# A change to a kernel

A Trainium2 kernel in Tile. Each change is traced through the code before it is run; then its result is given, and at the end why.

## The inputs

From the reference program:

~~~python
D_MODEL = 1024
BATCH = 1
SEQ = 256
DEPTH = 4
N_MIXERS = 3
N_META = 16
NORM_EPS = 1e-6
FOX_HEADS = 16
FOX_HEAD_DIM = D_MODEL // FOX_HEADS
FOX_Q_BLOCK = 128
FOX_IN = 4 * D_MODEL + FOX_HEADS
GLA_HEADS = 4
GLA_DK = D_MODEL // 2 // GLA_HEADS
GLA_DV = D_MODEL // GLA_HEADS
GLA_GATE_RANK = 16
GLA_GATE_NORMALIZER = 16.0
GLA_CHUNK = 64
GLA_QK = GLA_HEADS * GLA_DK
GLA_V = GLA_HEADS * GLA_DV
GLA_IN = 2 * GLA_QK + 2 * GLA_V + GLA_GATE_RANK
GDN_HEADS = 8
GDN_DK = 128
GDN_DV = 128
GDN_CONV = 4
GDN_CHUNK = 64
GDN_CONV_DIM = 2 * GDN_HEADS * GDN_DK + GDN_HEADS * GDN_DV
GDN_IN = GDN_CONV_DIM + GDN_HEADS * GDN_DV + 2 * GDN_HEADS
D_FF = ((-(-8 * D_MODEL // 3) + 255) // 256) * 256
N_FOX = (DEPTH + 2) // 3
N_GLA = (DEPTH + 1) // 3
N_GDN = DEPTH // 3
kernel_name = "fox_gla_gdn_interleaved_hybrid"
_drawn_inputs = setup_inputs
def setup_inputs(seed: int = 0) -> dict:
    key = jax.random.key(seed)
    ks = jax.random.split(key, 24)
    def nrm(k, shape, fan_in):
        return jax.random.normal(k, shape, jnp.float32) * (fan_in ** -0.5)
    def gain(k, shape):
        return 1.0 + 0.02 * jax.random.normal(k, shape, jnp.float32)
    dt = jnp.exp(jax.random.uniform(ks[20], (N_GDN, GDN_HEADS), jnp.float32, np.log(1e-3), np.log(1e-1)))
    return {
        "x": jax.random.normal(ks[0], (BATCH, SEQ, D_MODEL), jnp.float32),
        "meta_tokens": jax.random.normal(ks[1], (N_META, D_MODEL), jnp.float32),
        "norm_mix": gain(ks[2], (DEPTH, D_MODEL)),
        "norm_ffn": gain(ks[3], (DEPTH, D_MODEL)),
        "w_gate_up": nrm(ks[4], (DEPTH, D_MODEL, 2 * D_FF), D_MODEL),
        "w_down": nrm(ks[5], (DEPTH, D_FF, D_MODEL), D_FF),
        "fox_w_in": nrm(ks[6], (N_FOX, D_MODEL, FOX_IN), D_MODEL),
        "fox_b_f": 2.0 + 0.5 * jax.random.normal(ks[7], (N_FOX, FOX_HEADS), jnp.float32),
        "fox_q_gain": gain(ks[8], (N_FOX, FOX_HEAD_DIM)),
        "fox_k_gain": gain(ks[9], (N_FOX, FOX_HEAD_DIM)),
        "fox_w_out": nrm(ks[10], (N_FOX, D_MODEL, D_MODEL), D_MODEL),
        "gla_w_in": nrm(ks[11], (N_GLA, D_MODEL, GLA_IN), D_MODEL),
        "gla_w_alpha2": nrm(ks[12], (N_GLA, GLA_GATE_RANK, GLA_QK), GLA_GATE_RANK),
        "gla_b_alpha": 0.1 * jax.random.normal(ks[13], (N_GLA, GLA_QK), jnp.float32),
        "gla_o_gain": gain(ks[14], (N_GLA, GLA_DV)),
        "gla_w_out": nrm(ks[15], (N_GLA, GLA_V, D_MODEL), GLA_V),
        "gdn_w_in": nrm(ks[16], (N_GDN, D_MODEL, GDN_IN), D_MODEL),
        "gdn_conv_w": nrm(ks[17], (N_GDN, GDN_CONV, 1, GDN_CONV_DIM), GDN_CONV),
        "gdn_a_log": jnp.log(jax.random.uniform(ks[18], (N_GDN, GDN_HEADS), jnp.float32, 1.0, 16.0)),
        "gdn_dt_bias": dt + jnp.log(-jnp.expm1(-dt)),
        "gdn_o_gain": gain(ks[19], (N_GDN, GDN_DV)),
        "gdn_w_out": nrm(ks[21], (N_GDN, GDN_HEADS * GDN_DV, D_MODEL), GDN_HEADS * GDN_DV),
    }
def setup_inputs(seed=0):
    import zlib
    import numpy as np
    out = dict(_drawn_inputs(seed))
    spreads = {}
    factors = {'fox_q_gain': 7.305, 'fox_k_gain': 7.242, 'gla_o_gain': 4.715, 'gdn_o_gain': 7.16}
    for name, (base, spread) in spreads.items():
        noise = np.random.default_rng([zlib.crc32(name.encode()), seed]).standard_normal(out[name].shape)
        drawn = base * np.exp(spread * noise) if base else spread * noise
        out[name] = __import__('jax').numpy.asarray(drawn.astype(out[name].dtype))
    for name, factor in factors.items():
        out[name] = (out[name] * factor).astype(out[name].dtype)
    return out
~~~

## The kernel

This version passes the check below. Parts that the changes do not touch are left out, as marked.

~~~python
from contextlib import ExitStack
import numpy as np
import concourse.bass as bass
import concourse.tile as tile
from concourse import mybir
F32 = mybir.dt.float32
F32R = mybir.dt.float32r
I32 = mybir.dt.int32
AF = mybir.ActivationFunctionType
ALU = mybir.AluOpType
AX = mybir.AxisListType
PSUM = bass.MemoryType.PSUM
DM = 1024
NM = 16
T = 272
TP = 288
DFF = 2816
KD = DM // 128
KF = DFF // 128
EPS = 1e-6
TILES = ((0, 96), (96, 96), (192, 80))
BIG = 1e30
FOX_GROUP = 2
GLA_GROUP = 8
GLA_GATES = 6
GDN_KEYS = 5
GDN_FREE = 19
GDN_XC = 6
GDN_DECAYS = 4
GDN_ORDER = (
# ... lines 31 to 38 left out
OUT_WIDE = 6
KEPT = ("_const_", "_z_", "_wraw_", "_wsp_", "_ps_")
def _layers():
    return (("fox", 0), ("gla", 0), ("gdn", 0), ("fox", 1))
# ... lines 43 to 45 left out
    def cols(c0):
        blocks.append([(0, c0, 128)])
# ... lines 48 to 66 left out
def out_order(kind):
    if kind != "gdn":
        return [(i, k) for i in range(KD) for k in range(KD)]
    return [
        (i, k)
        for i0, i1 in ((0, OUT_WIDE), (OUT_WIDE, KD))
        for k0 in (0, KD // 2)
        for i in range(i0, i1)
        for k in range(k0, k0 + KD // 2)
    ]
# ... lines 77 to 93 left out
    def __init__(self):
        self.parts, self.at, self.n = [], {}, 0
    def add(self, name, a):
        a = np.asarray(a, np.float32)
        full = np.zeros((128, a.shape[1]), np.float32)
        full[: a.shape[0]] = a
        self.at[name] = (self.n, a.shape[1])
        self.n += a.shape[1]
        self.parts.append(full)
    def array(self):
        return np.ascontiguousarray(np.concatenate(self.parts, axis=1))
def col_tiles(v):
    return np.ascontiguousarray(np.asarray(v).reshape(-1, 128).T)
# ... lines 107 to 122 left out
def level_mask(n, m):
    s, t = np.arange(n)[:, None], np.arange(n)[None, :]
    return ((s // (2 * m) == t // (2 * m)) & (s % (2 * m) < m) & (t % (2 * m) >= m)).astype(np.float32)
def shape_consts():
    c = Cols()
    c.add("ident", np.eye(128))
    c.add("ones", np.full((128, 1), 1.0 / DM))
    strip = np.zeros((128, 270))
    strip[:64, 14] = 1.0 / 64
    strip[64:, 15] = 1.0 / 64
    strip[:, 142] = 1.0
    c.add("strip", strip)
    c.add("sel", np.tile(np.eye(32, 16), (4, 1)))
    return c
def fox_mask():
    out = np.zeros((96, 96 + 192 + 272), np.float32)
    at = 0
    for q0, n in TILES:
        w = q0 + n
        t, s = q0 + np.arange(n)[:, None], np.arange(w)[None, :]
        out[:n, at : at + w] = np.where(s > t, BIG, 0.0)
        at += w
    out2 = out.copy()
    out2[:80, :96] = out[16:96, :96]
    out2[80:, :96] = 0.0
    return np.concatenate([out, out2], axis=1)
def gla_masks():
    d = [np.eye(96)]
    for m in (1, 2, 4, 8, 16):
        f = level_mask(96, m).reshape(96, 96 // (2 * m), 2, m)[:, :, 1, :]
        d.append(f.reshape(96, 48))
    return np.concatenate(d, axis=1).astype(np.float32)
def gdn_masks():
    s = np.arange(96)[:, None]
    tri = np.where(s <= np.arange(96)[None, :], 0.0, -BIG)
    return np.concatenate([tri, -level_mask(96, 16).T], axis=1).astype(np.float32)
def resets():
    d = np.ones((128, 4, TP), np.float32)
    for t0, _ in TILES:
        d[:, :, t0] = 0.0
    return d.reshape(128, 4 * TP)
class Ev:
    def __init__(self):
        self.t = None
class Late:
    def __init__(self, at, ins, unit, aps):
        self.at, self.ins, self.unit = at, ins, unit
        self.after, self.marks = {ins.name}, {a.name for a in aps}
class Lane:
    def __init__(self, trunk, eng, fixed, per):
        self.trunk, self.eng, self.fixed, self.per = trunk, eng, fixed, per
        self.busy, self.table = [], ()
        self.order, self.wide, self.late, self.split, self.floor = [], False, [], 0.0, 0.0
    TABLES = {AF.Exp: (AF.Exp, AF.Tanh), AF.Ln: (AF.Ln,), AF.Tanh: (AF.Exp, AF.Tanh), AF.Silu: (AF.Silu, AF.Tanh)}
# ... lines 177 to 211 left out
        before = max([x for x in self.order if x[0] < at], default=None)
# ... lines 213 to 225 left out
        at = 0
        t = ready
        for at, (a, b) in enumerate(self.busy):
# ... lines 229 to 238 left out
    def __init__(self, at, z, evs, lo, done, most):
        self.at, self.nk, self.z, self.evs, self.lo, self.done, self.most = at, len(at), z, evs, lo, done, most
        self.left = list(range(self.nk))
        self.p = None
class Trunk:
    NBANK = 8
    OPEN = 3
    AHEAD = 2
    WBUFS = 3
    RAWS = 3
    LAT = 0.14
    TICK = 3.413
# ... lines 251 to 256 left out
        self.written, self.last, self.held = {}, {}, {}
# ... lines 258 to 266 left out
    def rank(self, t):
        self.tc.cur_priority = 1000 + int(t * 1000)
    def area(self, ap):
        row = ap.ap[0][0]
        lo = ap.offset % row
        p0 = ap.start_partition()
        return p0, p0 + ap.shape[0], lo, lo + 1 + sum((n - 1) * s for s, n in ap.ap[1:] if s > 0)
    def done_at(self, ap):
        t = 0.0 if any(n in ap.tensor.tag for n in KEPT) else self.epoch
        at = self.written.get(ap.name)
        if at:
            p0, p1, lo, hi = self.area(ap)
            for (a, b, c, d), w in at:
                if w > t and a < p1 and p0 < b and c < hi and lo < d:
                    t = w
        return t
    def touch(self, ap, t, write):
        name = ap.name
        self.last[name] = max(t, self.last.get(name, 0.0))
        if write:
            p0, p1, lo, hi = new = self.area(ap)
            at = self.written.setdefault(name, [])
            at[:] = [(o, w) for o, w in at if not (p0 <= o[0] and o[1] <= p1 and lo <= o[2] and o[3] <= hi)]
            at.append((new, t))
    def behind(self, ins, prev):
        info = mybir.DependencyInfo(mybir.DependencyClass.NoSync, mybir.DependencyReason.SCHED_ONLY)
        self.tc.add_manual_dep(ins, prev, info, reason="order")
    def new_pools(self):
        self.late, self.epoch = [], self.now
    def follow(self, ins, aps, before):
        self.late = [w for w in self.late if w.unit not in self.begun]
        if self.s.wide:
            for w in self.late:
                w.after.add(ins.name)
                w.marks.update(a.name for a in aps)
        elif self.late:
            marks = [a.name if a.tensor.tag.startswith(("ps_", "w_", "wh_", "wl_")) else a.tensor.tag for a in aps]
            for w in self.late:
                if before in w.after or any(m in w.marks for m in marks):
                    w.after.add(ins.name)
                    w.marks.update(marks)
    def load(self, out, in_, free=0.0):
        self.issued = max(self.issued, free) + 0.48
        self.rank(self.issued)
        ins = self.nc.sync.dma_start(out, in_)
        self.follow(ins.ins, [out], None)
        self.loaded = max(self.loaded, self.issued + 0.65) + max(0.2, out.free_size() * out.shape[0] * 4 / 360e3)
        self.touch(out, self.loaded + 0.9, True)
    def pe(self, ins, cost, cols, aps, ready):
        if self.prev is not None:
# ... lines 317 to 325 left out
        self.now += cost if self.warm else 2 * cost
        self.touch(aps[0], self.now + 0.07, True)
    def mm(self, out, lhsT, rhs, start=True, stop=True, share=1.0):
        n = out.free_size()
        if lhsT.dtype == F32R:
            cost = max(0.1, n / 2400.0 + 0.003)
        else:
            n *= 4
            cost = max(0.07 + 0.0009 * lhsT.free_size(), n / 2400.0 + 0.003) * share
        ins = self.nc.tensor.matmul(out, lhsT, rhs, start=start, stop=stop)
        self.pe(ins, cost, n * rhs.shape[0] / 128, (out, lhsT, rhs), max(self.done_at(lhsT), self.done_at(rhs)) + self.LAT)
    def tr(self, out, in_):
        n = in_.shape[0]
        ins = self.nc.tensor.transpose(out, in_, self.con("ident")[:n, :n])
        self.pe(ins, 0.11, n, (out, in_), self.done_at(in_) + self.LAT)
    def go(self, gen):
        self.tasks.append([self.now, self.seq, gen, None])
        self.seq += 1
    def set(self, ev, *aps):
        ev.t = max([self.now] + [self.done_at(a) + self.LAT for a in aps])
    def bank(self):
        while not self.room(1):
            yield 0.1
        return self.take()
    def bankn(self, n):
        while not self.room(n):
            yield 0.1
        return [self.take() for _ in range(n)]
    def room(self, n):
        self.freed = [t for t in self.freed if t > self.now]
        return self.banks + len(self.freed) + n <= self.NBANK
    def take(self):
        self.banks += 1
        p = self.psum.tile([128, 512], F32, tag="ps", name="ps")
        self.taken = [p.name] + self.taken[: 2 * self.NBANK]
        for w in self.late:
            if any(o in w.marks for o in self.taken[self.NBANK :]):
                w.marks.add(p.name)
        return p
    def free(self, p):
        self.banks -= 1
        self.freed.append(self.last[p.name] + self.LAT)
    def hold(self, name, n):
        while self.held.get(name, 0) >= n:
            yield 0.1
        self.held[name] = self.held.get(name, 0) + 1
    def drop(self, name):
        self.held[name] -= 1
    def turn(self):
        soon = []
        if not self.warm and self.step(soon):
            return True
        for t in self.tasks:
            at, ev = t[0], t[3]
# ... lines 380 to 388 left out
            except StopIteration:
                self.tasks.remove(t)
                return True
            t[0], t[3] = self.now, None
            if isinstance(r, Ev):
# ... lines 394 to 396 left out
            else:
                for a in r if isinstance(r, tuple) else (r,):
                    t[0] = max(t[0], self.done_at(a) + self.LAT)
            return True
        if self.step(soon):
            return True
        soon += [t for t in self.freed if t > self.now]
        if not soon:
            return False
        self.now = max(self.now, min(soon)) + 1e-6
        return True
    def step(self, soon):
        while True:
            oldest = self.oldest()
            for d in self.open:
                for k in d.left:
# ... lines 413 to 421 left out
                    self.block(d, k, u)
                    return True
            if not self.bg:
                return False
# ... lines 426 to 437 left out
    def oldest(self):
        while self.used.get(self.first, 0) == 8:
            del self.used[self.first]
            self.first += 1
        return self.first
    def when(self, d, k):
        ev = d.evs[k]
        if ev is not None and ev.t is None:
            return None
        u = d.at[k] // 8
        return max(ev.t if ev is not None else 0.0, self.units[u][2] if u in self.units else 0.0)
# ... lines 449 to 452 left out
        wh, wl, _ = self.units[u]
# ... lines 454 to 469 left out
    def make_unit(self):
        w = self.wraw.tile([128, 1024], F32, tag="w", name="w")
        slot = self.nunit % self.RAWS
        self.load(w, self.io["w"][self.nunit], self.read[slot])
        wh = self.wsp.tile([128, 1024], F32R, tag="wh", name="wh")
        wl = self.wsp.tile([128, 1024], F32R, tag="wl", name="wl")
        self.touch(wh, self.ended[self.nunit % self.WBUFS], True)
        self.s.wide = self.v.wide = True
        self.s.activation(wh, w, AF.Copy)
        self.v.tensor_sub(wl, w, wh)
# ... lines 480 to 482 left out
        self.nunit += 1
    def dense(self, z, evs, nk, done, lo=0, wait=True):
        at = range(self.nblock, self.nblock + nk)
        self.bg.append(Dense(at, z, evs, lo, self.after(self.rs_ev, done) if wait else done, self.OPEN))
        self.nblock += nk
    def after(self, ev, done):
        def f(p):
            yield ev
            yield from done(p)
        return f
    def drain(self, cond=None):
        while not (cond and cond()):
            if not self.turn():
                break
        if cond is None:
            assert not self.tasks and not self.bg and not self.open, (len(self.tasks), len(self.bg), self.banks, self.freed)
        else:
            assert cond(), (len(self.tasks), len(self.bg), self.banks, self.freed, self.now)
    def par(self, name, i=0, rows=128, n=1, base=0):
        at, _ = self.pcols.at[name]
        return self.par_t[base : base + rows, at + i : at + i + n]
    def con(self, name):
        at, n = self.ccols.at[name]
        return self.con_t[:, at : at + n]
    def rsqrt(self, pool, out, m, scale=1.0, rest=False):
        shp = [m.shape[0], m.shape[1]]
        v = self.v
        def t(n):
            return pool.tile(shp, F32, tag="rq" + n, name="rq" + n, bufs=1)
        yield from self.hold("rq", 1)
        y0, a, b = t("0"), t("1"), t("2")
        v.tensor_scalar(y0.bitcast(I32), m.bitcast(I32), -0.5, float(0x5F1FFFF9), ALU.mult, ALU.add)
        c = 0.703952253
        v.tensor_mul(a, y0, y0)
        v.tensor_mul(a, a, m)
        if rest:
            yield a
        v.scalar_tensor_tensor(y0, a, 2.38924456, y0, ALU.subtract, ALU.mult)
        v.tensor_mul(a, y0, y0)
        v.scalar_tensor_tensor(a, a, c * c, m, ALU.mult, ALU.mult)
        if rest:
            yield a
        v.scalar_tensor_tensor(b, a, 10.0 / 3.0, a, ALU.subtract, ALU.mult)
        v.tensor_scalar(b, b, 5.0, -0.375 * c * scale, ALU.add, ALU.mult)
        v.tensor_mul(out, b, y0)
        self.drop("rq")
    def parts(self, t):
        return [t[:, k] for k in range(t.shape[1])]
    def norm_part(self, k, gain):
        self.norm_z(k, gain)
        self.norm_sum(k)
    def norm_z(self, k, gain):
        h = self.h[:, k]
        if k == 0:
            self.new = [self.parts(self.zp.tile([128, KD, T], F32R, tag=n, name=n)) for n in ("zh", "zl")]
        zh, zl = self.new[0][k], self.new[1][k]
        g = self.par(gain, k)
        self.s.activation(zh, h, AF.Copy, scale=g)
        self.v.scalar_tensor_tensor(zl, h, g, zh, ALU.mult, ALU.subtract)
        self.set(self.z_ev[k], zl, zh)
    def norm_sum(self, k):
        sq = self.zp.tile([128, T], F32, tag="nsq", name="nsq", bufs=2)
        self.s.activation(sq, self.h[:, k], AF.Square)
        if k == 0:
            self.acc = sq
        else:
            acc = self.zp.tile([128, T], F32, tag="nacc", name="nacc", bufs=2)
            self.v.tensor_add(acc, self.acc, sq)
            self.acc = acc
    def norm_end(self):
        yield self.acc
        p = yield from self.bank()
        self.mm(p[:, :T], self.con("ones").to_broadcast([128, 128]), self.acc)
        self.v.tensor_scalar(self.ms, p[:, :T], EPS, None, ALU.add)
        self.free(p)
        yield from self.rsqrt(self.zp, self.rs, self.ms, rest=True)
        self.set(self.rs_ev)
    def next_norm(self):
        self.z_ev = [Ev() for _ in range(KD)]
        self.rs_ev = Ev()
        self.ms = self.zp.tile([128, T], F32, tag="ms", name="ms")
        self.rs = self.zp.tile([128, T], F32, tag="rs", name="rs", bufs=2)
    def split(self, hi, lo, x):
        self.s.activation(hi, x, AF.Copy)
        self.v.tensor_sub(lo, x, hi)
# ... lines 568 to 570 left out
            def f(p):
                self.v.tensor_add(self.h[:, i, lo:T], self.h[:, i, lo:T], p[:, lo:T])
                self.free(p)
                if gain:
                    self.norm_part(i, gain)
                    if i == KD - 1:
                        yield from self.norm_end()
                if store:
                    nc.sync.dma_start(self.io["out"][i], self.h[:, i, NM:T])
                return
                yield
# ... lines 582 to 590 left out
    def hilo_rows(self, st, x, r0):
        n = x.shape[0]
        hi, lo = st[r0 : r0 + n], st[32 - r0 : 32 - r0 + n]
        self.v.tensor_copy(hi, x)
        self.v.tensor_sub(lo, x, hi)
    def pick(self, rows, h, n=128):
        return self.sel[rows, h : h + 1].to_broadcast([rows.stop - rows.start, n])
    def rows_tile(self, pool, name, n=T, rows=128, bufs=None):
        st = pool.tile([128, n], F32R, tag=name, name=name, bufs=bufs)[:rows]
        self.v.tensor_scalar(st, self.con_t[:rows, 0:1].to_broadcast([rows, n]), 0.0, None, ALU.mult)
        return st
    def log1p_exp(self, pool, x, n, tags, bufs=None):
        shp = [x.shape[0], n]
        e, u, l = (pool.tile(shp, F32, tag=s, name="l1p", bufs=bufs) for s in tags)
        self.v.scalar_tensor_tensor(e, x, -1.0, x, ALU.mult, ALU.min)
        self.s.activation(e, e, AF.Exp)
        self.v.tensor_scalar(u, e, 1.0, None, ALU.add)
        self.s.activation(l, u, AF.Ln)
        self.v.scalar_tensor_tensor(e, u, 1.0, e, ALU.subtract, ALU.subtract)
        yield e
        self.v.tensor_scalar(u, u, -0.5, 1.5, ALU.mult, ALU.add)
        self.v.tensor_mul(e, e, u)
        yield e
        self.v.tensor_sub(l, e, l)
        yield l
    def ready(self, kind, last):
        cx = ExitStack()
        pp = cx.enter_context(self.tc.tile_pool(name="pre" + kind, bufs=1))
        v = self.v
        if kind == "fox":
            w = sum(t0 + n for t0, n in TILES)
            mask = pp.tile([96, w], F32, tag="mask", name="mask")
            self.load(mask, self.io["fmask"][:, (w if last else 0) : (2 * w if last else w)])
            self.pre = mask
        elif kind == "gla":
            mask = pp.tile([96, 96 + 5 * 48], F32, tag="mask", name="mask")
            self.load(mask, self.io["gmask"])
            wa = pp.tile([16, 512], F32, tag="wa", name="wa")
            self.load(wa, self.io["wa"])
            self.pre = mask, wa
        else:
            half = pp.tile([96, 96], F32, tag="half", name="half")
            self.load(half, self.io["dmask"][:, 96:192])
            tri = self.zp.tile([128, T], F32, tag="nsq", name="tri", bufs=2)[:96, :96]
            self.load(tri, self.io["dmask"][:, 0:96])
            dmask = pp.tile([96, 176], F32R, tag="mask", name="mask")
            v.tensor_copy(dmask[:, 0:96], tri)
            v.tensor_copy(dmask[:, 96:176], tri[:, 0:80])
            eye = pp.tile([96, 96], F32R, tag="eye", name="eye")
            v.tensor_copy(eye, self.con("ident")[:96, :96])
            bs = self.rows_tile(pp, "bs")
            brs = self.rows_tile(pp, "brs", T, 128)
            self.pre = half, dmask, eye, bs, brs
        return cx
    def ffn(self, lo, gain, store):
        z, evs, rs = self.new, self.z_ev, self.rs
        self.new_pools()
        with self.tc.tile_pool(name="ffn", bufs=1) as ap, self.tc.tile_pool(name="ffe", bufs=3) as ep:
            ah = ap.tile([128, KF, T], F32R, tag="ah", name="ah")
            al = ap.tile([128, KF, T], F32R, tag="al", name="al")
            a_ev = [Ev() for _ in range(KF)]
            s2s = {}
            def gate(j):
                def f(p):
                    t = ep.tile([128, T], F32, tag="t", name="t")
                    self.v.tensor_mul(t[:, lo:], p[:, lo:T], rs[:, lo:])
                    self.free(p)
                    self.s.activation(t[:, lo:], t[:, lo:], AF.Silu)
                    s2 = ep.tile([128, T], F32, tag="s2", name="s2")
                    self.v.tensor_mul(s2[:, lo:], t[:, lo:], rs[:, lo:])
                    s2s[j] = s2
                    return
                    yield
                return f
            def up(j):
                def f(p):
                    a = ep.tile([128, T], F32, tag="a", name="a")
                    self.v.tensor_mul(a[:, lo:], p[:, lo:T], s2s[j][:, lo:])
                    self.free(p)
                    self.split(ah[:, j, lo:], al[:, j, lo:], a[:, lo:])
                    self.set(a_ev[j], ah[:, j], al[:, j])
                    return
                    yield
                return f
            for j in range(KF):
                self.dense(z, evs, KD, gate(j), lo)
                self.dense(z, evs, KD, up(j), lo)
            self.drain(lambda: len(self.bg) <= 2)
            if gain:
                self.next_norm()
            self.add_out((self.parts(ah), self.parts(al)), a_ev, KF, gain, lo, store)
            self.drain(lambda: not self.bg and not self.open)
    def fox(self, j, lo, gain):
        v, s, g = self.v, self.s, self.g
        z, zev, rs, ms = self.new, self.z_ev, self.rs, self.ms
        ident = self.con("ident")
        qt = [(max(t0, lo), t0 + n) for t0, n in TILES]
        offs, w = [], 0
        for t0, n in TILES:
            offs.append(w)
            w += t0 + n
        self.new_pools()
        with ExitStack() as cx:
            cp = cx.enter_context(self.tc.tile_pool(name="foxc", bufs=1))
            tp = cx.enter_context(self.tc.tile_pool(name="foxt", bufs=2))
            mask = self.pre
            qg = cp.tile([128, 1], F32, tag="qg", name="qg")
            v.tensor_scalar(qg, self.par(f"fox_qg{j}"), -0.125, None, ALU.mult)
            kg = self.par(f"fox_kg{j}")
            cs_ev = Ev()
            qk_ev = [Ev() for _ in range(KD)]
            v_ev = [Ev() for _ in range(KD)]
            o_ev = [Ev() for _ in range(KD)]
            oh_ev = [Ev() for _ in range(KD)]
            raws, vs, csx = {}, {}, {}
            osb = cp.tile([128, KD, T], F32, tag="osb", name="osb")
            oh = cp.tile([128, KD, T], F32R, tag="oh", name="oh")
            ol = cp.tile([128, KD, T], F32R, tag="ol", name="ol")
            def f_done(p):
                x = cp.tile([16, T], F32, tag="fx", name="fx")
                v.tensor_mul(x, p[:16, :T], rs[:16])
                self.free(p)
                v.tensor_scalar(x, x, self.par(f"fox_bf{j}", rows=16), None, ALU.add)
                *_, l = self.log1p_exp(tp, x, T, ("mm", "y", "mm"))
                v.scalar_tensor_tensor(x, x, 0.0, l, ALU.min, ALU.add)
                one = cp.tile([16, T], F32, tag="one", name="one")
                g.memset(one, 1.0)
                c = cp.tile([16, T], F32, tag="fc", name="fc")
                v.tensor_tensor_scan(c, one, x, 0.0, ALU.mult, ALU.add)
                cs = self.rows_tile(cp, "cs", T + 288, 128)
                for r in (0, 64):
                    self.hilo_rows(cs[r : r + 64, :T], c, 0)
                v.tensor_copy(cs[:, T : T + 96], cs[:, 0:96])
                v.tensor_copy(cs[:, T + 96 : T + 288], cs[:, 0:192])
                csx[0] = cs
                self.set(cs_ev, cs)
                return
                yield
            ssqs = {}
            GP = FOX_GROUP
            def qk_done(jp, which):
                grp, i = jp // GP, 2 * (jp % GP) + which
                def f(p):
                    raw = tp.tile([128, T], F32, tag=f"raw{i}", name="raw", bufs=2)
                    s.activation(raw, p[:, :T], AF.Copy)
                    sq = tp.tile([128, T], F32, tag="sq", name="sq", bufs=3)
                    s.activation(sq, p[:, :T], AF.Square)
                    self.free(p)
                    raws[jp, which] = raw
                    yield sq
                    if i == 0:
                        ssqs[grp] = yield from self.bank()
                    ssq = ssqs[grp]
                    n = 4 * GP
                    self.mm(ssq[:, :T], self.con("strip")[:, 14 - 2 * i : 142 - 2 * i], sq, i == 0, i == 2 * GP - 1)
                    if i == 2 * GP - 1:
                        mm = tp.tile([n, T], F32, tag="mm", name="mm")
                        v.scalar_tensor_tensor(mm, ms[:n], EPS, ssq[:n, :T], ALU.mult, ALU.add)
                        self.free(ssq)
                        y = tp.tile([n, T], F32, tag="y", name="y")
                        yield from self.rsqrt(self.zp, y, mm)
                        ys = self.rows_tile(tp, "ys")
                        self.hilo_rows(ys, y, 0)
                        yield ys
                        for i2 in range(2 * GP):
                            jq = grp * GP + i2 // 2
                            p = yield from self.bank()
                            self.mm(p[:, :T], self.sel2[:, i2], ys)
                            r = raws[jq, i2 % 2]
                            v.scalar_tensor_tensor(r, r, kg if i2 % 2 else qg, p[:, :T], ALU.mult, ALU.mult)
                            self.free(p)
                            if i2 % 2:
                                self.set(qk_ev[jq], r, raws[jq, 0])
                return f
            def v_done(jp):
                def f(p):
                    vt = tp.tile([128, T], F32, tag="vt", name="vt")
                    v.tensor_mul(vt, p[:, :T], rs)
                    self.free(p)
                    yield vt
                    pv = yield from self.bank()
                    for i3, (t0, n) in enumerate(TILES):
                        self.tr(pv[:n, i3 * 128 : i3 * 128 + 128], vt[:, t0 : t0 + n])
                    vsb = tp.tile([96, 3, 128], F32, tag="v", name="vsb", bufs=2 * GP)
                    s.activation(vsb[:, 0:2].rearrange("p a b -> p (a b)"), pv[:96, 0:256], AF.Copy)
                    s.activation(vsb[:80, 2], pv[:80, 256:384], AF.Copy)
                    self.free(pv)
                    vs[jp] = vsb
                    self.set(v_ev[jp], vsb)
                return f
            def attend(jp):
                yield cs_ev
                yield qk_ev[jp]
                yield v_ev[jp]
                if jp:
                    yield s_ev[jp - 1]
                cs = csx[0]
                qn, kn, vsb = raws[jp, 0], raws[jp, 1], vs[jp]
                pa0, pb0, pa1, pb1 = yield from self.bankn(4)
                pa, pb = (pa0, pa1), (pb0, pb1)
                R = [slice(64 * hh, 64 * hh + 64) for hh in range(2)]
                for hh in range(2):
                    r, hd = R[hh], 2 * jp + hh
                    self.mm(pa[hh][:96, :288], self.pick(r, hd, 96), cs[r, T : T + 288], True, False)
                    self.mm(pb[hh][:80, :T], self.pick(r, hd, 80), cs[r, :T], True, False)
                sm = [tp.tile([96, w], F32, tag="sm", name="sm") for _ in range(2)]
                pr = [tp.tile([96, w], F32, tag="pr", name="pr", bufs=4) for _ in range(2)]
                mn, su, ri = ([tp.tile([96, 3], F32, tag=t, name=t) for _ in range(2)] for t in ("mn", "su", "ri"))
                views = [[], []]
                for i3, (a, b) in enumerate(qt):
                    nq = b - a
                    for hh in range(2):
                        src = (pa[hh][:nq, 0:96], pa[hh][:nq, 96:288], pb[hh][:nq, :T])[i3]
                        self.mm(src, qn[R[hh], a:b], kn[R[hh], :b], False, i3 > 0)
                        views[hh].append((slice(0, nq), slice(offs[i3], offs[i3] + b), src))
                for hh in range(2):
                    for i3, (rows, cols, src) in enumerate(views[hh]):
                        v.tensor_tensor_reduce(sm[hh][rows, cols], src, mask[rows, cols], 1.0, BIG, ALU.add, ALU.min, mn[hh][rows, i3 : i3 + 1])
                    for i3, (rows, cols, src) in enumerate(views[hh]):
                        s.activation(pr[hh][rows, cols], sm[hh][rows, cols], AF.Exp, bias=mn[hh][rows, i3 : i3 + 1], scale=-1.0, accum_out=su[hh][rows, i3 : i3 + 1])
                    for i3, (rows, cols, src) in enumerate(views[hh]):
                        v.reciprocal(ri[hh][rows, i3 : i3 + 1], su[hh][rows, i3 : i3 + 1])
                        v.tensor_scalar(pr[hh][rows, cols], pr[hh][rows, cols], ri[hh][rows, i3 : i3 + 1], None, ALU.mult)
                self.free(pa0)
                self.free(pa1)
                self.set(s_ev[jp])
                yield pr[0]
                pts, pt2 = [], []
                for hh in range(2):
                    pt = yield from self.bank()
                    for i3, (a, b) in enumerate(qt):
                        for k3 in range(i3 + 1):
                            t0, n = TILES[k3]
                            src = pr[hh][: b - a, offs[i3] + t0 : offs[i3] + t0 + n]
                            if k3 == 0:
                                dst = pt[:n, a:b]
                            elif k3 == 1:
                                dst = pt[:n, T + a - 96 : T + b - 96]
                            else:
                                dst = pb[hh][:n, T : T + 80]
                            self.tr(dst, src)
                    x = tp.tile([96, 448], F32, tag="pts", name="pts")
                    x2 = tp.tile([80, 80], F32, tag="pt2", name="pt2")
                    s.activation(x[:, lo:], pt[:96, lo:448], AF.Copy)
                    v.tensor_copy(x2, pb[hh][:80, T : T + 80])
                    self.free(pt)
                    self.free(pb[hh])
                    pts.append(x)
                    pt2.append(x2)
                    if hh == 0:
                        yield pr[1]
                po = yield from self.bank()
                for i3 in range(3):
                    for hh in range(2):
                        r = R[hh]
                        if i3 == 0:
                            self.mm(po[r, lo:T], vsb[:96, 0, r], pts[hh][:, lo:T], True, False, 0.5)
                        elif i3 == 1:
                            self.mm(po[r, 96:T], vsb[:96, 1, r], pts[hh][:, T:448], False, False, 0.5)
                        else:
                            self.mm(po[r, 192:T], vsb[:80, 2, r], pt2[hh], False, True, 0.5)
                s.activation(osb[:, jp, lo:], po[:, lo:T], AF.Copy, scale=0.5)
                self.free(po)
                self.set(o_ev[jp], osb[:, jp])
            s_ev = [Ev() for _ in range(KD)]
            def gate_done(jp):
                def f(p):
                    gt = tp.tile([128, T], F32, tag="gt", name="gt", bufs=3)
                    v.tensor_mul(gt[:, lo:], p[:, lo:T], rs[:, lo:])
                    self.free(p)
                    s.activation(gt[:, lo:], gt[:, lo:], AF.Tanh, scale=0.5)
                    yield o_ev[jp]
                    og = tp.tile([128, T], F32, tag="og", name="og")
                    v.scalar_tensor_tensor(og[:, lo:], gt[:, lo:], 1.0, osb[:, jp, lo:], ALU.add, ALU.mult)
                    self.split(oh[:, jp, lo:], ol[:, jp, lo:], og[:, lo:])
                    self.set(oh_ev[jp], oh[:, jp], ol[:, jp])
                return f
# ... lines 868 to 881 left out
    def gla(self, j, lo, gain):
        v, s, g = self.v, self.s, self.g
        z, zev, rs = self.new, self.z_ev, self.rs
        W = 4 * TP
        self.new_pools()
        with ExitStack() as cx:
            kp = cx.enter_context(self.tc.tile_pool(name="glak", bufs=1))
            tp = cx.enter_context(self.tc.tile_pool(name="glat", bufs=2))
            cx1 = cx.enter_context(ExitStack())
            cp = cx1.enter_context(self.tc.tile_pool(name="glac", bufs=1))
            lp = cx1.enter_context(self.tc.tile_pool(name="glal", bufs=2))
            mask, wa = self.pre
            rst = lp.tile([128, W], F32, tag="qe", name="rst")
# ... lines 895 to 897 left out
            def flat(a):
                return a.rearrange("p a b -> p (a b)")
            def t4(pool, name):
                return pool.tile([128, 4, TP], F32, tag=name, name=name)
            b, q, k = (t4(cp, n) for n in ("b", "q", "k"))
            kes = [t4(cp, f"ke{i}") for i in range(2)]
            for t in kes:
                g.memset(flat(t), 0.0)
            at = [kp.tile([96, 4, TP - t0], F32, tag=f"at{t0}", name="at") for t0, _ in TILES]
            vsb = [kp.tile([n, KD, 128], F32, tag=f"v{t0}", name="vsb") for t0, n in TILES]
            sr = kp.tile([128, KD, T], F32, tag="sr", name="sr")
# ... lines 909 to 912 left out
            def a_done(p):
                al = cp.tile([16, T], F32, tag="al", name="al")
# ... lines 915 to 919 left out
                for hd in range(4):
# ... lines 921 to 923 left out
                    self.free(p)
                for l in self.log1p_exp(lp, flat(xg), W, ("d", "e", "d")):
                    yield l
                v.scalar_tensor_tensor(flat(xg), flat(xg), 0.0, l, ALU.min, ALU.add)
# ... lines 928 to 930 left out
            def qk_done(hd, dst, cst, ev):
                def f(p):
                    v.scalar_tensor_tensor(dst[:, hd, :T], p[:, :T], cst, rs, ALU.mult, ALU.mult)
                    self.free(p)
                    if hd == 0:
                        g.memset(dst[:, :, T:], 0.0)
                    self.set(ev[hd], dst[:, hd])
                    return
                    yield
                return f
            def v_done(i):
                def f(p):
                    vt = tp.tile([128, T], F32, tag="vt", name="vt")
                    v.tensor_mul(vt, p[:, :T], rs)
                    self.free(p)
                    yield vt
                    pv = yield from self.bank()
                    for i3, (t0, n) in enumerate(TILES):
                        self.tr(pv[:n, i3 * 128 : i3 * 128 + 128], vt[:, t0 : t0 + n])
                    for i3, (t0, n) in enumerate(TILES):
                        s.activation(vsb[i3][:, i], pv[:n, i3 * 128 : i3 * 128 + 128], AF.Copy)
                    self.free(pv)
                    self.set(v_ev[i], *(t[:, i] for t in vsb))
                return f
            def r_done(i):
                def f(p):
                    v.tensor_mul(sr[:, i], p[:, :T], rs)
                    self.free(p)
                    s.activation(sr[:, i], sr[:, i], AF.Silu)
                    self.set(r_ev[i], sr[:, i])
                    return
                    yield
                return f
            def blk(a, half, m):
                return a.rearrange("p h (n x c) -> p (h n) x c", x=2, c=m)[:, :, half, :]
            def tl(a, x, y):
                return a.rearrange("p h (i c) -> p (h i) c", c=96)[:, :, x:y]
            def decays(d, ke, q_span, k_span):
                e, qe = t4(lp, "e"), t4(lp, "qe")
                s.activation(flat(e), flat(d), AF.Exp, scale=1.0 / 16.0)
                v.tensor_mul(q_span(qe), q_span(q), q_span(e))
                v.tensor_mul(k_span(ke), k_span(k), k_span(e))
                return qe
            levels = ["diag", 1, 2, 4, 8, 16, 32, 64, "far"]
            done_ev = [Ev() for _ in levels]
            def level(li):
# ... lines 977 to 1058 left out
                if count[0] == len(levels) - 1:
                    cx1.close()
                    self.new_pools()
                    post[0] = cx.enter_context(self.tc.tile_pool(name="glav", bufs=1))
# ... lines 1063 to 1067 left out
            def out(i):
# ... lines 1069 to 1074 left out
                obs[i] = post[0].tile([128, T], F32, tag="ob", name="ob", bufs=KD)
# ... lines 1076 to 1078 left out
                sq = tp.tile([128, T], F32, tag="sq", name="sq", bufs=3)
# ... lines 1080 to 1090 left out
            def wrap(grp):
                yield s_ev[grp]
                mm = tp.tile([8, T], F32, tag="mm", name="mm")
                v.tensor_scalar(mm, banks[grp][:8, :T], 1.0 / 256.0, EPS, ALU.mult, ALU.add)
                self.free(banks[grp])
                yield from self.out_norm(
                    lambda n: post[0].tile([128, T], F32R, tag=n, name=n, bufs=KD), tp, mm, obs, g_ev, oh_ev,
                    range(GLA_GROUP * grp, GLA_GROUP * grp + GLA_GROUP), lambda i: i // 2 % (GLA_GROUP // 2))
# ... lines 1099 to 1116 left out
    def finish(self, oh_ev, gain, lo, order=None):
        self.oh_ready = False
        self.next_norm()
        self.add_out((self.oh, self.ol), oh_ev, KD, gain, lo, order=order)
        self.drain(lambda: not self.bg and not self.open)
    def gated(self, i, ob, o_ev, sr, r_ev, g_ev, col):
        yield o_ev[i]
        yield r_ev[i]
        self.v.scalar_tensor_tensor(ob[i], ob[i], col, sr[:, i], ALU.mult, ALU.mult)
        self.set(g_ev[i], ob[i])
    def out_norm(self, new, tp, mm, ob, g_ev, oh_ev, tiles, row):
        v = self.v
        y = self.zp.tile([128, T], F32, tag="nsq", name="y", bufs=2)[:8]
        yield from self.rsqrt(self.zp, y, mm)
        ys = self.rows_tile(self.zp, "nacc", bufs=2)
        self.hilo_rows(ys, y, 0)
        for i in tiles:
            self.oh[i], self.ol[i] = new("oh"), new("ol")
        self.oh_ready = True
        yield ys
        for i in tiles:
# ... lines 1138 to 1141 left out
            og = tp.tile([128, T], F32, tag="vt", name="og")
# ... lines 1143 to 1147 left out
    def gdn(self, j, lo, gain):
# ... lines 1149 to 1151 left out
        H = 8
        self.new_pools()
        with ExitStack() as cx:
            cp = cx.enter_context(self.tc.tile_pool(name="gdnc", bufs=1))
            tp = cx.enter_context(self.tc.tile_pool(name="gdnt", bufs=2))
            cx1 = cx.enter_context(ExitStack())
            gp = cx1.enter_context(self.tc.tile_pool(name="gdng", bufs=1))
            half_mask, dmask, eye, bs, brs = self.pre
            be = gp.tile([128, T], F32, tag="be", name="be")
            rc = gp.tile([96, 3, 128], F32, tag="rc", name="rc")
            rk = gp.tile([96, 24], F32, tag="rk", name="rk")
            ga, gl, gx = (gp.tile([96, 1056], F32, tag="g", name=n, bufs=3) for n in ("ga", "gl", "gx"))
            d01, l01 = (gp.tile([96, H, 448], F32, tag=n, name=n) for n in ("d01", "l01"))
            d2, l2 = (gp.tile([80, H, 80], F32, tag=n, name=n) for n in ("d2", "l2"))
            xm, xt = ([gp.tile([96, H, 96], F32, tag=f"{n}{i3}", name=n) for i3 in range(3)] for n in ("xm", "xt"))
            sr = cp.tile([128, KD, T], F32, tag="sr", name="sr")
# ... lines 1168 to 1173 left out
            def ab_done(p):
                x = tp.tile([128, T], F32, tag="q", name="ax", bufs=9)[:8]
# ... lines 1176 to 1178 left out
                s.activation(be, be, AF.Tanh, scale=0.5)
                for l in self.log1p_exp(tp, x, T, "qqq", bufs=9):
                    yield l
                v.scalar_tensor_tensor(x, x, 0.0, l, ALU.max, ALU.subtract)
                ea = gp.tile([8, 1], F32, tag="ea", name="ea")
# ... lines 1184 to 1186 left out
                b = tp.tile([128, T], F32, tag="q", name="b", bufs=9)[:8]
# ... lines 1188 to 1191 left out
                rr = tp.tile([128, T], F32, tag="q", name="rr", bufs=9)
# ... lines 1193 to 1207 left out
            def scaled_in(p):
                yield from self.hold("xc", GDN_XC)
                xc = tp.tile([128, 3 + T], F32, tag="xc", name="xc", bufs=GDN_XC)
                g.memset(xc[:, 0:3], 0.0)
                v.tensor_mul(xc[:, 3:], p[:, :T], rs)
                self.free(p)
                return xc
            def conv(tidx, xc, dst, silu=True):
                w = self.par("gdn_cw", 4 * tidx, n=4)
                yc = tp.tile([128, T], F32, tag="yc", name="yc", bufs=3) if silu else dst
                s.activation(yc, xc[:, 3:], AF.Copy, scale=w[:, 3:4])
                for i in (2, 1, 0):
                    v.scalar_tensor_tensor(yc, xc[:, i : i + T], w[:, i : i + 1], yc, ALU.mult, ALU.add)
                self.drop("xc")
                if silu:
                    s.activation(dst, yc, AF.Silu)
            def square(src):
                sq = tp.tile([128, T], F32, tag="sq", name="sq", bufs=4)
                s.activation(sq, src, AF.Square)
                return sq
            def row_sum(name, i, sq):
                if i % 4 == 0:
                    bank[name] = yield from self.bank()
                self.mm(bank[name][:, :T], self.con("strip")[:, 142 - i % 4 : 270 - i % 4], sq, i % 4 == 0, i % 4 == 3)
                self.drop("sq")
            def decay():
# ... lines 1234 to 1242 left out
                for i0 in range(0, H, GDN_DECAYS):
                    ps = yield from self.bankn(GDN_DECAYS)
                    for i, p in enumerate(ps, i0):
                        self.mm(p[:96, 0:T], self.pick(slice(0, 128), i, 96), bs, True, False)
                        self.mm(p[:96, T:448], self.pick(slice(0, 128), i, 96), bs[:, 96:], False, False)
                        self.mm(p[:96, 0:96], eye, dmask[:, 0:96], False, False)
                        self.mm(p[:96, T:448], eye, dmask, False, True)
                    for i, p in enumerate(ps, i0):
                        for out, c0, n, i3, kind in (
# ... lines 1252 to 1258 left out
            def k_done(i):
                def f(p):
                    yield b_ev
                    kt[i] = tp.tile([128, T], F32, tag="k", name="k", bufs=8)
# ... lines 1263 to 1274 left out
                    if i == H - 1:
                        pk = bank["k"]
                        mk = gp.tile([96, 24], F32, tag="mk", name="mk")
# ... lines 1278 to 1280 left out
                        self.free(pk)
                        yield from self.rsqrt(self.zp, rk, mk)
                        yield rk
                        p = yield from self.bank()
# ... lines 1285 to 1293 left out
            def scaled(i, p, p2, t01, t2):
                c = slice(i, i + 1)
                v.scalar_tensor_tensor(t01[:, i, 0:T], p[:96, 0:T], rk[:, c], d01[:, i, 0:T], ALU.mult, ALU.mult)
                v.scalar_tensor_tensor(t01[:, i, T:448], p[:96, T:448], rk[:, 8 + i : 9 + i], d01[:, i, T:448], ALU.mult, ALU.mult)
                v.scalar_tensor_tensor(t2[:, i], p2[:80, 0:80], rk[:80, 16 + i : 17 + i], d2[:, i], ALU.mult, ALU.mult)
                self.free(p)
                self.free(p2)
            def gram(i):
# ... lines 1302 to 1306 left out
                kb = tp.tile([128, T], F32, tag="yc", name="kb", bufs=3)
# ... lines 1308 to 1321 left out
            def place(n, q):
                return 16 if n == 80 and q == 2 else 32
            def inverse():
# ... lines 1325 to 1339 left out
                tmp = gp.tile([96, 3, 128], F32, tag="vn", name="tmp", bufs=3).rearrange("p i c -> p (i c)")
# ... lines 1341 to 1361 left out
            def merge(grp, i3):
# ... lines 1363 to 1366 left out
                ym = gp.tile([96, 1056], F32, tag="g", name="ym", bufs=3)[:, 0:384].rearrange("p (h c) -> p h c", h=4)
# ... lines 1368 to 1371 left out
                def half(a, hf):
                    return a[..., :nn].rearrange("p (n x c) -> p n x c", x=2, c=m)[:, :, hf, :]
# ... lines 1374 to 1428 left out
            def q_done(i):
                def f(p):
                    xc = yield from scaled_in(p)
                    yield in_ev
                    t = tp.tile([128, T], F32, tag="q", name="q", bufs=9)
# ... lines 1434 to 1438 left out
                    if i % 4 == 3:
                        pq = bank[f"q{i // 4}"]
                        wq[i // 4] = gp.tile([8, T], F32, tag=f"wq{i // 4}", name="wq")
# ... lines 1442 to 1453 left out
            def v_done(i):
                def f(p):
# ... lines 1456 to 1458 left out
                    vt = tp.tile([128, T], F32, tag="vt", name="vt")
# ... lines 1460 to 1463 left out
                    vb = gp.tile([96, 384], F32, tag=f"vb{i}", name="vb").rearrange("p (i c) -> p i c", i=3)
# ... lines 1465 to 1473 left out
            def solve(i):
# ... lines 1475 to 1481 left out
                vn = gp.tile([96, 3, 128], F32, tag="vn", name="vn", bufs=3)
# ... lines 1483 to 1495 left out
                po = yield from self.bank()
                self.mm(po[:, 0:T], vn[:96, 0], d01[:, i, 0:T], True, False)
                self.mm(po[:, 96:T], vn[:96, 1], d01[:, i, T:448], False, False)
                self.mm(po[:, 192:T], vn[:80, 2], d2[:, i], False, True)
                obs[i] = tp.tile([128, T], F32, tag="q", name="ob", bufs=9)
                s.activation(obs[i], po[:, :T], AF.Copy)
# ... lines 1502 to 1510 left out
            def wrap(grp):
                yield s_ev[grp]
                mm = self.zp.tile([128, T], F32, tag="nsq", name="mm", bufs=2)[:8]
# ... lines 1514 to 1516 left out
                if grp == 0:
                    for e in a_ev:
                        yield e
                    def new(n):
                        return tp.tile([128, T], F32R, tag="k", name=n, bufs=8)
                else:
                    cx1.close()
                    self.new_pools()
                    post = cx.enter_context(self.tc.tile_pool(name="gdno", bufs=1))
                    def new(n):
                        return post.tile([128, T], F32R, tag=n, name=n, bufs=4)
                yield from self.out_norm(
                    new, tp, mm, obs, g2_ev, oh_ev, range(4 * grp, 4 * grp + 4), lambda i: i % 4)
            def r_done(i):
                def f(p):
                    v.tensor_mul(sr[:, i], p[:, :T], rs)
                    self.free(p)
                    for e in d_ev:
                        yield e
                    s.activation(sr[:, i], sr[:, i], AF.Silu)
                    self.set(r_ev[i], sr[:, i])
                return f
# ... lines 1539 to 1556 left out
    def run(self):
        nc, tc = self.nc, self.tc
        self.new_pools()
        with ExitStack() as cx:
            cp = cx.enter_context(tc.tile_pool(name="const", bufs=1))
            self.zp = cx.enter_context(tc.tile_pool(name="z", bufs=1))
            self.wraw = cx.enter_context(tc.tile_pool(name="wraw", bufs=self.RAWS))
            self.wsp = cx.enter_context(tc.tile_pool(name="wsp", bufs=self.WBUFS))
            self.psum = cx.enter_context(tc.tile_pool(name="ps", bufs=self.NBANK, space=PSUM))
            self.h = cp.tile([128, KD, T], F32, name="h")
            self.par_t = cp.tile([128, self.pcols.n], F32, name="par")
            self.con_t = cp.tile([128, self.ccols.n], F32, name="con")
            self.sel = cp.tile([128, 16], F32R, name="sel")
            self.sel2 = cp.tile([128, 4, 128], F32R, name="sel2")
# ... lines 1571 to 1582 left out
            def start():
                for k in range(KD):
                    self.norm_z(k, f"g_mix{self.layers[0][0]}")
                for k in range(KD):
                    self.norm_sum(k)
                self.v.tensor_copy(self.sel, self.con("sel"))
                pairs = self.con("sel")[:, 0:8].rearrange("p (i a) -> p i a", a=2)
                self.v.tensor_copy(
                    self.sel2.rearrange("p i (a b) -> p i a b", a=2), pairs[:, :, :, None].to_broadcast([128, 4, 2, 64]))
                yield from self.norm_end()
# ... lines 1593 to 1621 left out
def kernel(**inputs):
# ... lines 1623 to 1628 left out
    io = {
        k: nc.dram_tensor(f"in_{k}_dram", v.shape, mybir.dt.from_np(v.dtype), kind="ExternalInput").ap()
        for k, v in arrays.items()
    }
    io["out"] = nc.dram_tensor("out_0_dram", (KD, 128, T - NM), F32, kind="ExternalOutput").ap()
# ... lines 1634 to 1639 left out
~~~

## The check

Each version is built for the chip and then run in the instruction-level simulator with its race detector on. The run must end, and the outputs must be finite and agree with the reference within bounds. A version can fail by a data race, a semaphore race, a deadlock, NaN or inf, wrong values, a read of memory that it has not written, or a refusal by the build. The simulator fills memory that was never written with NaN and refuses most reads of bytes that still belong to an earlier tile. Tile gives a tile its slot at its first write; tiles of one tag take their slots in the order in which the code first writes them, while other ready work may be reordered; a deadlock over slots is found when the kernel is built.

## Change 1, to the kernel above

~~~diff
--- before.py
+++ after.py
@@ -711,21 +711,23 @@
                 v.tensor_mul(x, p[:16, :T], rs[:16])
                 self.free(p)
                 v.tensor_scalar(x, x, self.par(f"fox_bf{j}", rows=16), None, ALU.add)
-                *_, l = self.log1p_exp(tp, x, T, ("mm", "y", "mm"))
+                for l in self.log1p_exp(cp, x, T, ("f0", "f1", "f2")):
+                    yield l
                 v.scalar_tensor_tensor(x, x, 0.0, l, ALU.min, ALU.add)
+                yield x
                 one = cp.tile([16, T], F32, tag="one", name="one")
                 g.memset(one, 1.0)
                 c = cp.tile([16, T], F32, tag="fc", name="fc")
                 v.tensor_tensor_scan(c, one, x, 0.0, ALU.mult, ALU.add)
+                yield c
                 cs = self.rows_tile(cp, "cs", T + 288, 128)
                 for r in (0, 64):
                     self.hilo_rows(cs[r : r + 64, :T], c, 0)
+                    yield cs
                 v.tensor_copy(cs[:, T : T + 96], cs[:, 0:96])
                 v.tensor_copy(cs[:, T + 96 : T + 288], cs[:, 0:192])
                 csx[0] = cs
                 self.set(cs_ev, cs)
-                return
-                yield
             ssqs = {}
             GP = FOX_GROUP
             def qk_done(jp, which):
@@ -748,7 +750,7 @@
                         v.scalar_tensor_tensor(mm, ms[:n], EPS, ssq[:n, :T], ALU.mult, ALU.add)
                         self.free(ssq)
                         y = tp.tile([n, T], F32, tag="y", name="y")
-                        yield from self.rsqrt(self.zp, y, mm)
+                        yield from self.rsqrt(self.zp, y, mm, rest=True)
                         ys = self.rows_tile(tp, "ys")
                         self.hilo_rows(ys, y, 0)
                         yield ys
~~~

### Trace

1. The diff, hunk by hunk.
 - `f_done`: the call `log1p_exp(tp, x, T, ("mm", "y", "mm"))`, consumed in one go, becomes a loop that yields, over pool `cp` (bufs=1) with new tags `f0`, `f1`, `f2`, each [16, 272] F32.
 - `f_done`: new `yield x`, `yield c`, and `yield cs` twice in the `for r in (0, 64)` loop; the trailing `return`/`yield` pair goes.
 - `qk_done`: `rsqrt(self.zp, y, mm)` gains `rest=True`, so two `yield a` happen while "rq" is held.

2. Is `f_done` still a generator? It holds `yield l`, so calling `f(p)` returns a generator, and `after` uses `yield from done(p)`. The removed pair was only there to make it one. Closed.

3. What does `l` hold after the loop? `log1p_exp` yields `e`, `e`, then `l`. The for target ends on the third yield, which is `l`, the tile of `f2`; the old `*_, l` took the same last item. The generator finishes after the third yield, then `scalar_tensor_tensor(x, x, 0.0, l, ALU.min, ALU.add)` reads it. In `log1p_exp`, `e` is written by the first instruction, `u` from `e`, `l` by the `Ln` activation, each before its reads. Values are unchanged: min(x,0) + (e - l), with l rewritten by `tensor_sub(l, e, l)`.

4. Tags and slots. Formerly `e` and `l` shared tag "mm" in `tp` with two slots, and `u` used "y". Now each of three tags has one tile in one slot, with `bufs=None` giving the pool's 1. Does another tile in `cp` use `f0`..`f2`? Printed tags are qg, osb, oh, ol, fx, one, fc, cs; none collides. `f_done` runs once per layer, for one gate block with 16 heads (the left-out dense calls are not shown, but `csx[0]` and tag "cs" in a bufs=1 pool fit one call). So no slot is waited on.

5. With "mm" and "y" no longer used by `f_done`, those tags serve only `qk_done` groups: 8 pairs / 2 = 4 groups, two slots each. Could two groups now interleave, with `rest=True`? Group 0 writes `mm`, then holds "rq" and yields; group 1 may write its own `mm`, the second slot, and wait at `hold("rq", 1)`. A third group's `mm` would need group 0's slot, released after group 0's `b`-stage reads. Group 2's first write would be traced perhaps while group 0 is still mid-rsqrt: then a VectorE instruction waiting for group 0's last read of `mm`, traced later, is the worry.

6. Can that arise? Group 0's remaining rsqrt yields wait on `a`, a few VectorE instructions, around a microsecond or less. Group 2's `mm` follows at least eight further dense blocks of 8 K-steps, each about 0.116 µs times the number of split products, so several microseconds per block. The scheduler turns tasks by time, so group 0 resumes far before. The slots are also claimed in written order, and Tile's release depends on all accessors of the tile. Closed on spacing, not on a hard guard.

7. "rq" tiles: `y0, a, b` have bufs=1 in `zp`, shape [8, 272] here. Could another rsqrt enter during the yield? `yield from self.hold("rq", 1)` blocks any second user until `self.drop("rq")`, after the final `tensor_mul(out, b, y0)`. That line closes it; `norm_end` already used `rest=True` through the same lock. The holder waits on nothing but data times, so it always drops.

8. `raws`: `raw{i}` has bufs=2 over 4 groups, i in 0..3. Group 2's raw for i=0 reuses group 0's slot, whose last readers are the `attend(0)`/`attend(1)` matmuls. A delay of cs adds to that: `attend` waits `yield cs_ev`. Is `f_done` delayed much? Seven-odd yields of sub-microsecond to a few-microsecond waits (Exp, Ln, table loads). Whether dense qk blocks are gated by attend progress lies in the left-out call lines (868 to 881). If group 2's raw is traced before `attend(0)`, its write waits for later ScalarE/PE work; in trace order, the reads are still from the old tile, which a later-written tile of that tag cannot take until release. Could that cycle? ScalarE's raw copy would wait on attend matmuls that need cs, from VectorE. Before the change `cs_ev` still came from the same block, and `attend` also needed `qk_ev`, which is the later condition. Group 0's `qk_ev` comes after its own `yield ys` and bank waits.

9. `yield cs` inside the loop: `cs` has been zeroed by `rows_tile` and partly written. `self.area(ap)` takes a full tile; `done_at(cs)` works. Other tasks reach cs only by `csx[0]`, set at the end, guarded by `cs_ev`. `x` and `p`: `self.free(p)` is traced after the read of p. `rs[:16]` is read before any yield. Closed.

10. The memset of `one` is on GpSimd in SBUF, unchanged. Partition starts 0, 32, 64 and 96 are unchanged.

11. Space: three tiles of 272*4 = 1088 bytes, 3264 bytes per partition more. The total cannot be formed from the printed lines. Known FoX part: osb/oh/ol are 26112, cs 2240, tp tiles about 50 KiB; weights 9*4096 = 36864; zh/zl 17408; h 8704; nothing printed shows 208 KiB reached.

12. Weighing: no hard fault found. The riskiest access is the `rq` scratch across yields, closed by `hold("rq", 1)`; residual risk is slot order on `raw` and `mm` when work is shifted. The forecast is a pass.

Verdict before the run: it passes the check (chance of passing: 77 in 100).

### Result

The version passed the check.

## Why change 1 passed

A near version deadlocked:

~~~text
DeadlockException: Deadlock detected!
Tile mm_382 (needed by I-383, InstTensorScalarPtr from kernel.py::204) is waiting for a slot of tag 'mm' (without tag= or offset=, a tile's tag is its name) of pool 'foxt' (bufs=2); all of that tag's slots are held by l1p_331, l1p_333.
Tile w_539 (needed by I-540, InstDMACopy from kernel.py::311) is waiting for a slot of tag 'w' (without tag= or offset=, a tile's tag is its name) of pool 'wraw' (bufs=3); all of that tag's slots are held by w_406, w_441, w_494.
If the tiles on a line above must be live at the same time, raise bufs= for their tag or give some of them another tag.
  line 1636, in kernel: with tile.TileContext(nc) as tc:
~~~

From that version to this one:

~~~diff
--- before.py
+++ after.py
@@ -712,5 +712,5 @@
                 self.free(p)
                 v.tensor_scalar(x, x, self.par(f"fox_bf{j}", rows=16), None, ALU.add)
-                for l in self.log1p_exp(tp, x, T, ("mm", "y", "mm")):
+                for l in self.log1p_exp(cp, x, T, ("f0", "f1", "f2")):
                     yield l
                 v.scalar_tensor_tensor(x, x, 0.0, l, ALU.min, ALU.add)
~~~

The easiest place to break was the new `yield l`. `log1p_exp` now hands control back while its scratch tiles still have reads to come, so other tasks can issue instructions in between.

In the near version `e` and `l` took both slots of tag "mm" in pool `tp` (bufs=2), while `u` took "y". During a yield `qk_done` reached `mm = tp.tile([n, T], F32, tag="mm", name="mm")` and its first write. The message shows it: `mm_382` waits, and "all of that tag's slots are held by l1p_331, l1p_333". A slot comes back only after every accessor of its tile, and the later reads of `e` and `l` come behind the waiting write. That they are kept behind it by order edges on the vector queue is likely; those lines are left out. The waiting `w_539` is likely a consequence.

The line that differs, `self.log1p_exp(cp, x, T, ("f0", "f1", "f2"))`, gives each tile its own tag and slot in `cp`, and no other printed tile uses those tags. `qk_done` then meets only its own tiles on "mm" and "y". Before the change, `*_, l =` ran the generator to its end without handing control back, which protected the shared tags. The slot rules come from the check and the code, the holders from the message.

On a chip. No chip run of this version is shown, and a pass in the simulator leaves that open.

The trace in hindsight. The forecast was right. Step 4 decided it, with one tile and one slot per new tag, but it did not say why "mm" was unsafe across the yields: both slots stay held by tiles whose remaining reads come later. Step 5 looked only at groups of `qk_done` against each other. It is also false in "released after group 0's `b`-stage reads": `rsqrt` reads `m`, here `mm`, for the last time in `v.scalar_tensor_tensor(a, a, c * c, m, ALU.mult, ALU.mult)`, before the second `yield a`, and the lines that write `b` and `out` read only `a`, `b` and `y0`.

Step 8 is false in "whose last readers are the `attend(0)`/`attend(1)` matmuls" for i=0: `raw0` of group 0 is `raws[0, 0]`, which among the attend tasks only `attend(0)` reads.

Step 6 closed its point only on estimated times and block order, and step 8 left its point open on left-out call lines. The pass settles for the build and the simulator that neither `mm` nor `raw` deadlocks and that the space suffices.

To carry over. When yields are added inside a routine that was run through at once, check every scratch tag it shares with other tasks: count the slots its live tiles hold at each yield, and whether another task's first write to that tag can come before their last reads.
